# Two-layer transformer trunk: delta-rule recurrence, forget-gated attention, two gated feed-forward blocks

A Trainium2 kernel in Tile, and a series of changes to it. Each change is traced through the code, then its result is given.

The kernel emits its work from Python generators: `main` streams weight columns and projections, and spawned tasks such as `attention`, `values` and `forget` interleave with it by named signals. The function `product` takes each fp32 operand as a high and a low part and adds three matmuls per contraction step in PSUM, whose banks have the tags prj, mid, sm and ob. In the attention layer `forget` builds a prefix sum per token and head, `crow` carries it through DRAM, and each pair's `nck` tile adds it to scores that have queries on partitions and keys on columns. `attention` writes normalised weights into `pp`, and `values` transposes them through mid, multiplies by `vt` into one bank `o_ps[0]` and finally splits that bank into `oT[pr]`. Tile slots bound how far tasks run ahead: tag b has 20, tag w 8, sm and mid 2 each, ob 1.

## The inputs

The reference program's inputs, by name, type and shape:

~~~text
x: float32 [1, 512, 1024]
pre_mix_norm: float32 [2, 1024]
post_mix_norm: float32 [2, 1024]
pre_ffn_norm: float32 [2, 1024]
post_ffn_norm: float32 [2, 1024]
w_ffn_in: float32 [2, 1024, 5632]
w_ffn_out: float32 [2, 2816, 1024]
gdn_w_in: float32 [1, 1024, 4112]
gdn_conv: float32 [1, 4, 3072]
gdn_a_log: float32 [1, 8]
gdn_dt_bias: float32 [1, 8]
gdn_out_norm: float32 [1, 128]
gdn_w_out: float32 [1, 1024, 1024]
kv_norm: float32 [1024]
w_kv: float32 [1024, 2064]
b_forget: float32 [16]
fox_w_q: float32 [1, 1024, 1024]
fox_w_o: float32 [1, 1024, 1024]
~~~

## The kernel

This version passes the check below. Parts that the changes do not touch are left out, as marked.

~~~python
from contextlib import ExitStack, nullcontext
import numpy as np
import concourse.bass as bass
import concourse.tile as tile
from concourse import mybir
from concourse._compat import with_exitstack
F32 = mybir.dt.float32
F32R = mybir.dt.float32r
BF16 = mybir.dt.bfloat16
AF = mybir.ActivationFunctionType
ALU = mybir.AluOpType
AX = mybir.AxisListType
P = 128
T = 512
D = 1024
KT = D // P
NC = T // P
GH = 8
FH = 16
DFF = 2816
FT = DFF // P
EPS = 1e-6
NEG = -1e30
# ... lines 24 to 41 left out
):
    nc = tc.nc
    PE, DVE, ACT, POOL = nc.tensor, nc.vector, nc.scalar, nc.gpsimd
    def pool(name, bufs=1, **kw):
        return ctx.enter_context(tc.tile_pool(name=name, bufs=bufs, **kw))
# ... lines 47 to 56 left out
    def nm(s):
        counter[0] += 1
        return f"{s}_{counter[0]}"
    def t2(tag, bufs, dt=F32, p=None):
        return (p or kpool).tile([P, T], dt, tag=tag, bufs=bufs, name=nm(tag))
    def a_tile():
        return t2("a", 8, p=apool)
    def w_tile():
        return t2("w", 8)
    def h_pair():
        return hpool.tile([P, 2, T], F32R, tag="h", bufs=8, name=nm("h"))
    def b_pair(dt=F32R):
        return bpool.tile([P, 2, T], dt, tag="b", bufs=20, name=nm("b"))
    def small(shape, tag, bufs, dt=F32):
        return spool.tile(shape, dt, tag=tag, bufs=bufs, name=nm(tag))
    def bank(tag, bufs):
        return psum.tile([P, T], F32, tag=tag, bufs=bufs, name=nm(tag))
    def prj():
        return bank("prj", 3)
    def mid():
        return bank("mid", 2)
    def sm():
        return bank("sm", 2)
    def obank():
        return bank("ob", 1)
    def f(ap):
        return ap.bitcast(F32)
    def ck(c, n=P):
        return slice(c * n, (c + 1) * n)
    cst_sb = const.tile([P, 2, P], F32, name="cst_sb")
    ident, U = (cst_sb[:, i] for i in range(2))
    cst_w = w_tile()
    SL, negm = (cst_w[:, ck(i)] for i in range(2))
    gains_sb = const.tile([P, gains.shape[1]], F32, name="gains_sb")
    heads_sb = const.tile([P, 32], F32, name="heads_sb")
    conv_sb = const.tile([P, 24, 4], F32, name="conv_sb")
    def gain(i, kt):
        return gains_sb[:, i * KT + kt : i * KT + kt + 1]
    PRE_MIX, POST_MIX, PRE_FFN, POST_FFN, KVN = 0, 2, 4, 6, 8
    onorm = gains_sb[:, 9 * KT : 9 * KT + 1]
    identb = const.tile([P, P], BF16, name="identb")
    negb = const.tile([P, P], BF16, name="negb")
    SLR = const.tile([P, P], F32R, name="SLR")
    ones = const.tile([P, P], F32, name="ones")
    mhalf = const.tile([P, NC], F32, name="mhalf")
    phalf = const.tile([P, NC], F32, name="phalf")
    junk0 = const.tile([P, 1], F32, name="junk0")
# ... lines 104 to 106 left out
    def signal(name, after=0.0):
        signals[name] = now[0] + after
    def spawn(gen, prio=0.0):
        tasks.append([prio, len(tasks), now[0], gen, ()])
    def run():
        live = tasks
# ... lines 113 to 142 left out
    class Line:
        def __init__(self, eng, last=None):
            self.eng, self.last = eng, last
        def __getattr__(self, op):
            def emit(*args, **kw):
                with tc.issue_after(self.last.ins) if self.last else nullcontext():
                    self.last = getattr(self.eng, op)(*args, **kw)
                return self.last
            return emit
# ... lines 152 to 160 left out
    def land(pieces=1):
        i = len(landed)
        src, n, _, cols, _ = seq[i]
        t = wpool.tile([P, KT, P], F32, tag="wf", bufs=4, name=nm("wf"))
        landed.append(t)
        step = n // pieces
        return [lambda k=k: nc.sync.dma_start(out=t[:, k : k + step, :cols], in_=src[:, k : k + step])
                for k in range(0, n, step)]
    def halve(pieces=1, act=ACT, dve=None):
# ... lines 170 to 172 left out
        hi = wpool.tile([P, KT, P], F32R, tag="wh", bufs=4, name=nm("wh"))
        if not thin:
            lo = wpool.tile([P, KT, P], F32R, tag="wl", bufs=4, name=nm("wl"))
# ... lines 176 to 181 left out
        def piece(k):
            a, h, l = (w[:, k : k + step, :cols] for w in (t, hi, lo))
            act.activation(h, a, AF.Copy)
            (dve or eng).tensor_tensor(out=l, in0=a, in1=f(h), op=ALU.subtract)
        return [lambda k=k: piece(k) for k in range(0, n, step)]
    def unit():
        i = used[0]
        used[0] += 1
        while len(landed) < min(i + 5, len(seq)):
            for go in land():
                go()
        while len(ready) < min(i + 3, len(seq)):
            for go in halve():
                go()
        w = ready[i]
        ready[i] = None
        return w
    MM = 0.216
    def product(ps, w, k, xp, first, last, tok=slice(0, T)):
        hi, lo = w
        (pe_w if first else PE).matmul(ps, lhsT=hi[:, k], rhs=xp[:, 0, tok], start=first, stop=False)
        PE.matmul(ps, lhsT=lo[:, k], rhs=xp[:, 0, tok], start=False, stop=False)
        mm = PE.matmul(ps, lhsT=hi[:, k], rhs=xp[:, 1, tok], start=False, stop=last)
        if last:
            pe_w.last = mm
    def thin_product(ps, w, k, xp):
        for i in range(2):
            PE.matmul(ps[0:32], lhsT=w[:, k], rhs=xp[:, i], start=k == 0 and i == 0, stop=k == KT - 1 and i == 1)
    def products(ps, w, h, n=KT, first=True, last=True, tok=slice(0, T)):
        for k in range(n):
            product(ps, w, k, h[k], first and k == 0, last and k == n - 1, tok)
            if k % 2 == 1 or k == n - 1:
                yield (6 * MM * (tok.stop - tok.start) / T, 0.0)
    def split(pair, src):
        ACT.activation(pair[:, 0], src, AF.Copy)
        DVE.tensor_tensor(out=pair[:, 1], in0=src, in1=f(pair[:, 0]), op=ALU.subtract)
    HALF = (slice(0, T // 2), slice(T // 2, T))
    def accumulate(acc, src, k, tok, act=ACT, dve=DVE):
        sq = w_tile() if k else acc
        act.activation(sq[:, tok], src, AF.Square)
        if k:
            dve.tensor_tensor(out=acc[:, tok], in0=acc[:, tok], in1=sq[:, tok], op=ALU.add)
    def token_sums(ps, src, chunks):
        for i, c in enumerate(chunks):
            mm = PE.matmul(ps[:, c : c + 1], lhsT=src[:, ck(c)], rhs=ones[:, 0:1], start=True, stop=True)
            if i == 0:
                tc.keep_in_program_order(mm)
    def token_rsqrt(acc, tok, r, out_ps):
        cs = range(tok.start // P, tok.stop // P)
        sl = slice(cs[0], cs[-1] + 1)
# ... lines 232 to 243 left out
    def halves_of(x, k, sets, hs, tok, act=ACT, dve=DVE):
        for (g, _), h in zip(sets, hs):
            hi, lo, src = h[k][:, 0, tok], h[k][:, 1, tok], x[k][:, tok]
            act.activation(hi, src, AF.Copy, scale=gain(g, k))
            dve.scalar_tensor_tensor(out=lo, in0=src, scalar=gain(g, k), in1=f(hi), op0=ALU.mult, op1=ALU.subtract)
    class Norm:
        def __init__(self, name, sets):
            self.name, self.sets = name, sets
            self.h = [[alloc() for _ in range(KT)] for _, alloc in sets]
            self.acc, self.rs, self.r = w_tile(), w_tile(), small([P, NC], "tokn", 2)
        def factor(self, i, tok):
            ps = mid()
            yield from token_rsqrt(self.acc, tok, self.r, ps)
            ACT.activation(self.rs[:, tok], ps[:, tok], AF.Copy)
            signal(f"{self.name}.rs{i}", 0.8)
    def finish(x, mix, acc, g, tok):
        r = small([P, NC], "tokp", 2)
        ps = mid()
        yield (0.0, 1.0)
        yield from token_rsqrt(acc, tok, r, ps)
        rs = w_tile()
        ACT.activation(rs[:, tok], ps[:, tok], AF.Copy)
        for k in range(KT):
            m, xk = mix[k][:, tok], x[k][:, tok]
            if k in (0, 4):
                dve_e.scalar_tensor_tensor(out=m, in0=m, scalar=gain(g, k), in1=ps[:, tok], op0=ALU.mult, op1=ALU.mult)
                dve_e.tensor_tensor(out=xk, in0=m, in1=xk, op=ALU.add)
            else:
                pool_e.tensor_tensor(out=m, in0=m, in1=rs[:, tok], op=ALU.mult)
                dve_e.scalar_tensor_tensor(out=xk, in0=m, scalar=gain(g, k), in1=xk, op0=ALU.mult, op1=ALU.add)
            nc.sync.dma_start(out=out[:, k, tok], in_=xk)
            yield (0.0, 0.7)
    def boundary(i, x, mix, acc, g, norm):
        tok = HALF[i]
        r = small([P, NC], "tokp", 2)
        ps = mid()
        yield (0.0, 1.2)
        yield from token_rsqrt(acc, tok, r, ps)
        rs = w_tile()
        ACT.activation(rs[:, tok], ps[:, tok], AF.Copy)
        for k in range(KT):
            m = mix[k][:, tok]
            pool_b.tensor_tensor(out=m, in0=m, in1=rs[:, tok], op=ALU.mult)
        for k in range(KT + 1):
            if k < KT:
                m, xk = mix[k][:, tok], x[k][:, tok]
                dve_b.scalar_tensor_tensor(out=xk, in0=m, scalar=gain(g, k), in1=xk, op0=ALU.mult, op1=ALU.add)
            if k > 0:
                halves_of(x, k - 1, norm.sets[:1], norm.h[:1], tok, act_b, dve_b)
            yield (0.0, 0.8)
        signal(f"{norm.name}.h{i}", 0.5)
        if i == 1:
            for j in range(2):
                spawn(statistics(j, x, norm), -2)
    def statistics(i, x, norm):
        tok = HALF[i]
        yield (0.0, 3.0)
# ... lines 301 to 310 left out
    def mix_tiles():
        pairs = [b_pair(F32) for _ in range(KT // 2)]
        return [pairs[o // 2][:, o % 2] for o in range(KT)]
    def parts(n):
        return [range(k, min(k + KT, n)) for k in range(0, n, KT)]
    def out_products(ops, g, wait, x, norm_of, mix=None, last=False):
        norm = None
        added = mix is not None
        mix = mix or mix_tiles()
        acc = w_tile()
        def evac(o, ps, tok):
            if added:
                (dve_e if last else DVE).tensor_tensor(
                    out=mix[o][:, tok], in0=ps[:, tok], in1=mix[o][:, tok], op=ALU.add)
                accumulate(acc, mix[o][:, tok], o, tok)
            else:
                accumulate(acc, ps[:, tok], o, tok)
                ACT.activation(mix[o][:, tok], ps[:, tok], AF.Copy)
        full = slice(0, T)
        nk = len(ops)
        early = 0
        if wait:
            early = 3
            ws = [unit() for _ in range(early)]
            pss = [prj() for _ in range(early)]
            for w, ps in zip(ws, pss):
                yield from products(ps, w, ops, KT - 1, True, False)
            yield wait
            for o, (w, ps) in enumerate(zip(ws, pss)):
                product(ps, w, KT - 1, ops[KT - 1], False, True)
                evac(o, ps, full)
                yield (3 * MM, 0.0)
        for o in range(early, KT - TAIL):
            ps = prj()
            for r in parts(nk):
                yield from products(ps, unit(), ops[r[0] :], len(r), r[0] == 0, r[-1] == nk - 1)
            evac(o, ps, full)
        if last:
            ws = [unit() for _ in range(TAIL)]
            for tok in HALF:
                for j, w in enumerate(ws):
                    o = KT - TAIL + j
                    ps = prj()
                    yield from products(ps[:, tok], w, ops, nk, tok=tok)
                    with tc.high_priority():
                        evac(o, ps, tok)
                spawn(finish(x(), mix, acc, g, tok), -3)
            return None
        for i, tok in enumerate(HALF):
            for o in range(KT - TAIL, KT):
                ps = prj()
                for r in parts(nk):
                    yield from products(ps[:, tok], unit(), ops[r[0] :], len(r), r[0] == 0, r[-1] == nk - 1, tok)
                with tc.high_priority():
                    evac(o, ps, tok)
            if i == 0:
                norm = norm_of()
            spawn(boundary(i, x(), mix, acc, g, norm), -3)
        return norm
    TAIL = 3
    def add(w, eng, n=KT, cols=P, thin=False):
        seq.append((w, n, eng, cols, thin))
    def out_units(w, k0, nk, eng, tail=True, last=False):
        def one(o, e=None):
            for r in parts(nk):
                add(w[o][:, k0 + r[0] : k0 + r[-1] + 1], e or eng(), len(r))
        for o in range(KT - TAIL if tail else KT):
            one(o)
        if tail:
            for _ in HALF[: 1 if last else 2]:
                for o in range(KT - TAIL, KT):
                    one(o, DVE)
    def first_units(norm, n=3):
        ws = [unit() for _ in range(n)]
        pss = [prj() for _ in range(n)]
        for i, tok in enumerate(HALF):
            yield (f"{norm.name}.h{i}",)
            for k in range(KT):
                for w, ps in zip(ws, pss):
                    product(ps[:, tok], w, k, norm.h[0][k], k == 0, k == KT - 1, tok)
                yield (9 * MM / 2, 0.0)
        return set_aside(pss)
    def set_aside(pss):
        raw = [b_pair(F32) for _ in range((len(pss) + 1) // 2)]
        raw = [raw[i // 2][:, i % 2] for i in range(len(pss))]
        for t, ps in zip(raw, pss):
            ACT.activation(t, ps, AF.Copy)
        return raw
    def softplus_parts(dst, src, tmp, act=ACT, dve=DVE):
        relu, e, z, z2 = (tmp() for _ in range(4))
        dve.tensor_scalar(out=relu, in0=src, scalar1=0.0, scalar2=None, op0=ALU.max)
        dve.scalar_tensor_tensor(out=e, in0=relu, scalar=-2.0, in1=src, op0=ALU.mult, op1=ALU.add)
        act.activation(e, e, AF.Exp)
        dve.tensor_scalar(out=z, in0=e, scalar1=2.0, scalar2=None, op0=ALU.add)
        dve.reciprocal(out=z, in_=z)
        dve.tensor_tensor(out=z, in0=z, in1=e, op=ALU.mult)
        dve.tensor_tensor(out=z2, in0=z, in1=z, op=ALU.mult)
        dve.tensor_scalar(out=e, in0=z2, scalar1=1.0 / 19.0, scalar2=None, op0=ALU.mult)
        for n in (17, 15, 13, 11, 9, 7, 5, 3):
            dve.scalar_tensor_tensor(out=e, in0=e, scalar=1.0 / n, in1=z2, op0=ALU.add, op1=ALU.mult)
        dve.scalar_tensor_tensor(out=e, in0=e, scalar=1.0, in1=z, op0=ALU.add, op1=ALU.mult)
        dve.scalar_tensor_tensor(out=dst, in0=e, scalar=2.0, in1=relu, op0=ALU.mult, op1=ALU.add)
    def token_logits(ps, norm, dst, n=2):
        rows = w_tile()
        m = n * 16
        DVE.tensor_tensor(out=rows[0:m], in0=ps[0:m], in1=norm.rs[0:m], op=ALU.mult)
# ... lines 417 to 425 left out
    def sc(name, dt=F32):
        return const.tile([P, NC, GH], dt, name=name)
# ... lines 428 to 431 left out
    def blocks():
        return b_pair(F32).rearrange("p a (b c) -> p (a b) c", c=32)
# ... lines 434 to 462 left out
        def steps(hd):
            u2 = b_pair()
            for i, (part, eng) in enumerate(((ghi, DVE), (glr, POOL))):
                eng.tensor_tensor(
                    out=u2[:, i].rearrange("p (c t) -> p c t", t=P), in0=Ub,
                    in1=f(part)[:, :, hd : hd + 1].broadcast_to([P, NC, P]), op=ALU.mult,
                )
            return u2
# ... lines 471 to 484 left out
    def scaled(ps, rs):
        raw = a_tile()
        DVE.tensor_tensor(out=raw, in0=ps, in1=rs, op=ALU.mult)
        return raw
    def conv_taps(raw, i, dst, dve=DVE):
        ACT.activation(dst, raw, AF.Copy, scale=conv_sb[:, i, 3:4])
        for s in (1, 2, 3):
            dve.scalar_tensor_tensor(
                out=dst[:, s:], in0=raw[:, : T - s], scalar=conv_sb[:, i, 3 - s : 4 - s], in1=dst[:, s:],
                op0=ALU.mult, op1=ALU.add,
            )
    def k_post(hd, ps, rs):
        kT = KA[hd // 2][0][:, hd % 2]
        AT = KA[hd // 2][1][:, hd % 2]
# ... lines 499 to 524 left out
        for b in range(4):
            rows = slice(b * 32, b * 32 + 32)
            src = AT[rows].rearrange("p (c t) -> p c t", t=P)[:, :, b * 32 : b * 32 + 32]
            dst = diag[0][rows, hd * 4 : hd * 4 + 4]
            if b % 2:
                DVE.tensor_copy(dst, src)
            else:
                ACT.activation(dst, src, AF.Copy)
        yield (1.3, 0.0)
        signal(f"A{hd}", 3.0)
    def inverse():
# ... lines 536 to 542 left out
        for s in range(31):
            n, m = 31 - s, s + 1
            pr = small([P, 256], "pr", 1)[:, : n * m].rearrange("p (n m) -> p n m", m=m)
            DVE.tensor_tensor(
                out=pr, in0=A_l[:, s, s + 1 :].unsqueeze(2).broadcast_to([P, n, m]),
                in1=Tl[:, s : s + 1, 0:m].broadcast_to([P, n, m]), op=ALU.mult,
            )
            DVE.tensor_tensor(out=Tl[:, s + 1 :, 0:m], in0=Tl[:, s + 1 :, 0:m], in1=pr, op=ALU.subtract)
            yield (0.0, 0.3 + n * m * 0.0025)
        TTd = blocks()
        DVE.transpose(TTd.rearrange("p g c -> p c g"), Tl)
        Td = blocks()
        DVE.transpose(Td.rearrange("p g s -> p s g"), Tl.rearrange("p c s -> p s c"))
        yield (0.0, 2.0)
        for q in range(4):
            spawn(merge(q, TTd, Td), -1)
    def merge(q, TTd, Td):
        if q:
            yield (f"o{2 * q - 2}",)
        tn = a_tile().rearrange("p (c s) -> p c s", s=64)
        POOL.memset(tn[0:32, :, 32:64], 0.0)
        AT2 = KA[q][1].rearrange("p h (c t) -> p (h c) t", t=P)
        gs = slice(q * 8, q * 8 + 8)
        for b in range(4):
            rows = slice(b * 32, b * 32 + 32)
            DVE.tensor_copy(AT2[rows, :, b * 32 : b * 32 + 32], TTd[rows, gs])
            if b < 3:
                o = 32 if b == 1 else 0
                ACT.activation(tn[rows, :, o : o + 32], Td[rows, gs], AF.Copy)
        yield (0.0, 1.8)
        X = w_tile().rearrange("p (g s) -> p g s", s=64)
        ps = mid().rearrange("p (g s) -> p g s", s=64)
        for g8 in range(8):
            for p0 in (0, 64):
                PE.matmul(ps[p0 + 32 : p0 + 64, g8, 0:32], lhsT=AT2[p0 : p0 + 32, g8, p0 + 32 : p0 + 64],
                          rhs=tn[p0 : p0 + 32, g8, 0:32], start=True, stop=True)
        for p0 in (0, 64):
            DVE.tensor_copy(X[p0 + 32 : p0 + 64, :, 0:32], ps[p0 + 32 : p0 + 64, :, 0:32])
        yield (1.0, 1.2)
        ps = mid().rearrange("p (g s) -> p g s", s=64)
        for g8 in range(8):
            for p0 in (0, 64):
                PE.matmul(ps[p0 : p0 + 32, g8, 0:32], lhsT=X[p0 + 32 : p0 + 64, g8, 0:32],
                          rhs=AT2[p0 + 32 : p0 + 64, g8, p0 + 32 : p0 + 64], start=True, stop=True)
            PE.matmul(ps[32:64, g8, 0:32], lhsT=AT2[32:64, g8, 32:64], rhs=X[32:64, g8, 0:32], start=True, stop=True)
        for p0 in (0, 64):
            ACT.activation(AT2[p0 : p0 + 32, :, p0 + 32 : p0 + 64], ps[p0 : p0 + 32, :, 0:32], AF.Copy, scale=-1.0)
        ACT.activation(tn[32:64, :, 0:32], ps[32:64, :, 0:32], AF.Copy, scale=-1.0)
        yield (1.3, 1.8)
        ps = mid().rearrange("p (g s) -> p g s", s=64)
        for g8 in range(8):
            PE.matmul(ps[64:128, g8], lhsT=AT2[0:64, g8, 64:128], rhs=tn[0:64, g8], start=True, stop=True)
        X = w_tile().rearrange("p (g s) -> p g s", s=64)
        DVE.tensor_copy(X[64:128], ps[64:128])
        yield (1.0, 1.0)
        ps = mid().rearrange("p (g s) -> p g s", s=64)
        for g8 in range(8):
            PE.matmul(ps[0:64, g8], lhsT=X[64:128, g8], rhs=AT2[64:128, g8, 64:128], start=True, stop=True)
        ACT.activation(AT2[0:64, :, 64:128], ps[0:64], AF.Copy, scale=-1.0)
        yield (1.0, 0.0)
        signal(f"T{q}", 1.2)
    Q, V, Z = {}, {}, []
# ... lines 605 to 639 left out
    def z_post(hd, ps, rs):
        if hd % 2 == 0:
            Z.append(b_pair(F32))
        zs = Z[hd // 2][:, hd % 2]
        DVE.tensor_tensor(out=zs, in0=ps, in1=rs, op=ALU.mult)
        ACT.activation(zs, zs, AF.Silu)
        signal(f"z{hd}", 2.0)
    def recurrence(hd):
# ... lines 648 to 663 left out
        S = None
        for c in range(NC):
# ... lines 666 to 699 left out
            S = S2
# ... lines 701 to 721 left out
    def ffn_main(x, layer, norm, norm_of, last=False):
        h = norm.h[0]
        acts = []
        held = {}
        mix = None
        def done(j, ps):
            if j % 2 == 0:
                s = w_tile()
                DVE.tensor_tensor(out=s, in0=ps, in1=norm.rs, op=ALU.mult)
                ACT.activation(s, s, AF.Silu)
                held[0] = s
            else:
                u = w_tile()
                DVE.tensor_tensor(out=u, in0=ps, in1=norm.rs, op=ALU.mult)
                DVE.tensor_tensor(out=u, in0=u, in1=held[0], op=ALU.mult)
                a = b_pair()
                split(a, u)
                acts.append(a)
        raw = yield from first_units(norm)
        wait = f"{norm.name}.rs1"
        todo = list(enumerate(raw))
        for j in range(len(raw), 2 * F1):
            ps = obank() if j == len(raw) else prj()
            yield from products(ps, unit(), h)
            todo.append((j, ps))
            if j < len(raw) + 2 and signals.get(wait, 1e9) > now[0]:
                continue
            yield (wait,)
            for e in todo:
                done(*e)
            todo = []
        mix = mix_tiles()
        for o in range(KT):
            ps = prj()
            for r in parts(F1):
                yield from products(ps, unit(), [acts[k] for k in r], len(r), r[0] == 0, r[-1] == F1 - 1)
            ACT.activation(mix[o], ps, AF.Copy)
        del acts[:]
        for j in range(2 * F1, 2 * FT):
            ps = prj()
            yield from products(ps, unit(), h)
            done(j, ps)
        return (yield from out_products(acts, POST_FFN + layer, (), lambda: x, norm_of, mix, last))
    spf = const.tile([P, NC, FH], F32, name="spf")
    oT = [None] * (FH // 2)
    K, Qf, Vf = {}, {}, {}
    crow = [None]
    def forget(ps, norm):
        fl = small([P, NC, FH], "fl", 2)
        yield from token_logits(ps, norm, fl)
        DVE.scalar_tensor_tensor(
            out=fl, in0=fl, scalar=-1.0, in1=heads_sb[:, 16:32].unsqueeze(1).broadcast_to([P, NC, FH]),
            op0=ALU.mult, op1=ALU.subtract,
        )
        softplus_parts(spf, fl, lambda: small([P, NC, FH], "sp2", 4))
        yield (0.0, 5.0)
        ps = sm()
        for c in range(NC):
            PE.matmul(ps[:, ck(c, 16)], lhsT=U, rhs=spf[:, c], start=True, stop=c == 0)
            for j in range(c):
                PE.matmul(ps[:, ck(c, 16)], lhsT=ones, rhs=spf[:, j], start=False, stop=j == c - 1)
        ncum = small([P, NC, FH], "fl", 2)
        DVE.tensor_copy(ncum.rearrange("p c h -> p (c h)"), ps[:, : NC * FH])
        yield (1.3, 0.6)
        ps = mid()
        for c in range(NC):
            PE.transpose(ps[0:FH, ck(c)], ncum[:, c], ident)
        rows = w_tile()[0:FH]
        ACT.activation(rows, ps[0:FH], AF.Copy)
        crow[0] = dram.tile([FH, T], F32, name="crow")
        nc.sync.dma_start(out=crow[0], in_=rows)
        yield (0.43, 0.0)
        signal("crow", 2.0)
    HEAD = (slice(0, 64), slice(64, 128))
    def fk_post(pr, ps, rs):
        kf = w_tile()
        DVE.tensor_tensor(out=kf, in0=ps, in1=rs, op=ALU.mult)
        kk = b_pair()
        kl = kpool.tile([P, T], F32R, tag="w", bufs=8, name=nm("kl"))
        for j in range(2):
            ACT.activation(kk[HEAD[j], j], kf[HEAD[j]], AF.Copy)
            ACT.activation(kk[HEAD[1 - j], j], kf[HEAD[j]], AF.Copy)
            DVE.tensor_tensor(out=kl[HEAD[j]], in0=kf[HEAD[j]], in1=f(kk[HEAD[j], j]), op=ALU.subtract)
        K[pr] = (kk, kl)
        signal(f"fk{pr}", 4.0)
    def fq_post(pr, ps, rs):
        qf = w_tile()
        DVE.scalar_tensor_tensor(out=qf, in0=ps, scalar=0.125, in1=rs, op0=ALU.mult, op1=ALU.mult)
        qq = b_pair()
        for j in range(2):
            ACT.activation(qq[HEAD[j], j], qf[HEAD[j]], AF.Copy)
            DVE.tensor_tensor(out=qq[HEAD[1 - j], j], in0=qf[HEAD[j]], in1=f(qq[HEAD[j], j]), op=ALU.subtract)
        Qf[pr] = qq
        signal(f"fq{pr}", 3.5)
    def fv_post(pr, ps, rs):
        vf = w_tile()
        DVE.tensor_tensor(out=vf, in0=ps, in1=rs, op=ALU.mult)
        yield (0.0, 1.5)
        ps = mid()
        for c in range(NC):
            PE.transpose(ps[:, ck(c)], vf[:, ck(c)], ident)
        vt = w_tile()
        ACT.activation(vt, ps, AF.Copy)
        Vf[pr] = vt
        yield (0.43, 0.0)
        signal(f"fv{pr}", 1.0)
    def attention(pr):
        yield ("crow",)
        nck = b_pair(F32)
        nc.sync.dma_start(out=nck, in_=crow[0][2 * pr : 2 * pr + 2].unsqueeze(0).broadcast_to([P, 2, T]))
        yield (f"fk{pr}", f"fq{pr}") + ((f"as{pr - 1}",) if pr else ())
        kk, kl = K[pr]
        qq = Qf[pr]
        o_ps = [None]
        for i in range(NC):
            n = (i + 1) * P
            pp = b_pair(F32)
            m = small([P, 8], "m", 4)
            pss = [sm(), sm()]
            for j in range(2):
                PE.matmul(pss[j][:, :n], lhsT=qq[:, j, ck(i)], rhs=kk[:, j, :n], start=True, stop=False)
                PE.matmul(pss[j][:, :n], lhsT=qq[HEAD[j], j, ck(i)], rhs=kl[HEAD[j], :n], start=False, stop=False)
                PE.matmul(pss[j][:, ck(i)], lhsT=negb, rhs=identb, start=False, stop=True)
                DVE.tensor_tensor_reduce(
                    out=pp[:, j, :n], in0=pss[j][:, :n], in1=nck[:, j, :n], scale=1.0, scalar=-3e38,
                    op0=ALU.add, op1=ALU.max, accum_out=m[:, j : j + 1],
                )
                DVE.tensor_scalar(out=m[:, 2 + j : 3 + j], in0=m[:, j : j + 1], scalar1=-1.0, scalar2=None, op0=ALU.mult)
                ACT.activation(pp[:, j, :n], pp[:, j, :n], AF.Exp, bias=m[:, 2 + j : 3 + j], accum_out=m[:, 4 + j : 5 + j])
                DVE.reciprocal(out=m[:, 6 + j : 7 + j], in_=m[:, 4 + j : 5 + j])
                DVE.tensor_scalar(out=pp[:, j, :n], in0=pp[:, j, :n], scalar1=m[:, 6 + j : 7 + j], scalar2=None, op0=ALU.mult)
            spawn(values(pr, i, pp, o_ps), -1)
            yield (2 * (2 * n * 0.00042 + 0.06), 0.5 + 0.0025 * n)
        signal(f"as{pr}")
    def values(pr, i, pp, o_ps):
        n = (i + 1) * P
        yield (0.0, 2.5 + 0.006 * n)
        yield (f"fv{pr}",) + ((f"av{pr - 1}",) if pr and i == 0 else ()) + ((f"av{pr}.{i - 1}",) if i else ())
        vt = Vf[pr]
        if i == 0:
            o_ps[0] = obank()
        pT = b_pair(F32)
        for j in range(2):
            ps = mid()
            for b in range(i + 1):
                PE.transpose(ps[:, ck(b)], pp[:, j, ck(b)], ident)
            if j == 0:
                ACT.activation(pT[:, j, :n], ps[:, :n], AF.Copy)
            else:
                DVE.tensor_copy(pT[:, j, :n], ps[:, :n])
        yield (2 * n * 0.00084, 0.8 + n * 0.001)
        for b in range(i + 1):
            for j in range(2):
                PE.matmul(o_ps[0][64 * j : 64 * j + 64, ck(i)], lhsT=vt[:, b * P + 64 * j : b * P + 64 * j + 64],
                          rhs=pT[:, j, ck(b)], start=b == 0, stop=b == i)
        yield (2 * n * 0.001, 0.0)
        signal(f"av{pr}.{i}")
        if i == NC - 1:
            op = b_pair()
            split(op, o_ps[0])
            oT[pr] = op
            signal(f"av{pr}", 1.2)
            signal(f"oT{pr}", 2.0)
    phase = [0]
    def eng():
        phase[0] += 1
        return POOL if phase[0] % 3 == 0 else DVE
    def eng_mix():
        phase[0] += 1
        return DVE if phase[0] % 3 == 0 else POOL
    for hd in range(GH):
        add(w_gdn[8 + hd], DVE if hd < 3 else eng())
        if hd == 0:
            add(w_small[0], DVE, cols=16)
# ... lines 896 to 900 left out
    out_units(w_gdn_out, 0, KT, eng)
    def ffn_units(layer, last=False):
        for i in range(2):
            for j in range(2 * F1 * i, 2 * (FT if i else F1)):
                add(w_ffn_in[layer, j], DVE if j < 4 else eng())
            out_units(w_ffn_out[layer], F1 * i, FT - F1 if i else F1, eng, i == 1, last)
    ffn_units(0)
    QF = 6
    for pr in range(FH // 2):
        if pr < QF:
            add(w_q[pr], DVE)
        if pr == QF - 1:
            add(w_small[1], DVE, cols=16, thin=True)
            for i in range(QF):
                add(w_kv[i], eng_mix())
# ... lines 916 to 919 left out
    out_units(w_o, 0, KT, eng)
    ffn_units(1, True)
    def main():
        nc.gpsimd.dma_start(out=gains_sb, in_=gains)
        x0 = [a_tile() for _ in range(KT)]
        loads = [lambda k=k: nc.sync.dma_start(out=x0[k], in_=xT[:, k]) for k in range(KT)]
        first, logits, second = land(2), land(), land()
        for go in (loads[0], first[0], loads[1], first[1], loads[2], *logits, *loads[3:], *second):
            go()
        nc.gpsimd.dma_start(out=cst_sb, in_=cst[:, 0:2])
        nc.gpsimd.dma_start(out=cst_w[:, 0 : 2 * P].rearrange("p (a b) -> p a b", b=P), in_=cst[:, 2:4])
        nc.gpsimd.dma_start(out=heads_sb, in_=heads)
        nc.gpsimd.dma_start(out=conv_sb, in_=conv)
        DVE.memset(ones, 1.0)
        DVE.memset(mhalf, -0.5)
        DVE.memset(phalf, 0.5)
        ACT.activation(junk0, phalf[:, 0:1], AF.Exp)
        warm = mid()
        for _ in range(11):
            pe_w.matmul(warm[:, 0:P], lhsT=ones, rhs=ones, start=True, stop=True)
        n0 = Norm("n0", [(PRE_MIX, h_pair)])
        full = slice(0, T)
        first, logits = halve(2, act_s, dve_s), halve(1, act_s, dve_s)
        for k in range(KT + 2):
            if k < KT:
                halves_of(x0, k, n0.sets, n0.h, full, act_s, dve_s)
            if k < 2:
                first[k]()
            else:
                accumulate(n0.acc, x0[k - 2], k - 2, full, act_s, dve_s)
            if k == 2:
                logits[0]()
        dve_s.tensor_copy(identb, ident)
        dve_s.tensor_copy(negb, negm)
        dve_s.tensor_copy(SLR, SL)
        act_g.last, dve_g.last = act_s.last, dve_s.last
        now[0] = 6.0
        def first_factor():
            yield (0.0, 9.0)
            yield from n0.factor(0, full)
        spawn(first_factor(), -4)
        diag.append(blocks())
        h = n0.h[0]
        spawn(inverse(), -1)
        for hd in range(GH):
            if hd % 2 == 0:
                KA.append((b_pair(F32), b_pair(F32)))
            ps = prj()
            if hd == 0:
                ws, pb = [unit(), unit()], prj()
                for k in range(KT):
                    product(ps, ws[0], k, h[k], k == 0, k == KT - 1)
                    product(pb[:16], ws[1], k, h[k], k == 0, k == KT - 1)
                    yield (6 * MM, 0.0)
                spawn(gates(pb, n0), -3)
            else:
                yield from products(ps, unit(), h)
            spawn(k_post(hd, ps, n0.rs), -2)
        for hd in range(GH):
            ps = prj()
            yield from products(ps, unit(), h)
            z_post(hd, ps, n0.rs)
        for hd in range(GH):
            if hd >= 2:
                yield (f"o{hd - 2}",)
            for post in (q_post, v_post):
                ps = prj()
                yield from products(ps, unit(), h)
                spawn(post(hd, ps, n0.rs), -2)
            spawn(recurrence(hd), -1.5)
        x = []
        def reload():
            for k in range(KT):
                t = a_tile()
                nc.scalar.dma_start(out=t, in_=xT[:, k])
                x.append(t)
        yield tuple(f"og{i}" for i in range(GH - 1))
        def get_x():
            if not x:
                reload()
            return x
        n1 = yield from out_products(
            og, POST_MIX, (f"og{GH - 1}",), get_x, lambda: Norm("n1", [(PRE_FFN, h_pair)])
        )
        n2 = yield from ffn_main(x, 0, n1, lambda: Norm("n2", [(PRE_MIX + 1, h_pair), (KVN, b_pair)]))
        qs = yield from first_units(n2)
        pss = [obank(), prj(), prj()]
        for ps in pss:
            yield from products(ps, unit(), n2.h[0])
        qs += set_aside(pss)
        def queries():
            yield ("n2.rs1", "n2.g0", "n2.g1")
            for pr, t in enumerate(qs):
                fq_post(pr, t, n2.rs)
                yield (0.0, 2.0)
        spawn(queries(), -1)
        yield ("n2.g0", "n2.g1")
        ps = prj()
        w = unit()
        for k in range(KT):
            thin_product(ps, w, k, n2.h[1][k])
            yield (2 * MM, 0.0)
        spawn(forget(ps, n2), -3)
        for pr in range(FH // 2):
            if pr >= QF:
                ps = prj()
                yield from products(ps, unit(), n2.h[0])
                fq_post(pr, ps, n2.rs)
            ps = prj()
            yield from products(ps, unit(), n2.h[1])
            fk_post(pr, ps, n2.rs)
            spawn(attention(pr), -1.5)
            ps = prj()
            yield from products(ps, unit(), n2.h[1])
            spawn(fv_post(pr, ps, n2.rs), -2)
        yield tuple(f"oT{i}" for i in range(FH // 2 - 1))
        n3 = yield from out_products(
            oT, POST_MIX + 1, (f"oT{FH // 2 - 1}",), lambda: x, lambda: Norm("n3", [(PRE_FFN + 1, h_pair)])
        )
        yield from ffn_main(x, 1, n3, lambda: None, last=True)
    spawn(main(), 9)
    run()
def layout(x, pre_mix_norm, post_mix_norm, pre_ffn_norm, post_ffn_norm, w_ffn_in, w_ffn_out, gdn_w_in, gdn_conv,
           gdn_a_log, gdn_dt_bias, gdn_out_norm, gdn_w_out, kv_norm, w_kv, b_forget, fox_w_q, fox_w_o):
    c = np.ascontiguousarray
    def cols(w):
        k, m = w.shape
        return c(w.reshape(k // P, P, m // P, P).transpose(2, 1, 0, 3))
    def parts(v):
        return v.reshape(-1, P).T
    def rep(v):
        return np.broadcast_to(v[None], (P, v.shape[0]))
    gains = [parts(a[i]) for a in (pre_mix_norm, post_mix_norm, pre_ffn_norm, post_ffn_norm) for i in range(2)]
    gains += [parts(kv_norm), parts(gdn_out_norm[0])]
    s, t = np.meshgrid(np.arange(P), np.arange(P), indexing="ij")
    cst = np.stack([s == t, s <= t, s > t, np.where(s > t, NEG, 0.0)]).astype(np.float32).transpose(1, 0, 2)
    small = np.stack([gdn_w_in[0][:, 4 * D :], w_kv[:, 2 * D :]])
    ffn_in = []
    for w in w_ffn_in:
        b = cols(w)
        ffn_in.append(np.stack([b[:FT], b[FT:]], 1).reshape(2 * FT, P, KT, P))
    return {
        "xT": c(x[0].T.reshape(KT, P, T).transpose(1, 0, 2)),
        "gains": c(np.concatenate(gains, 1)),
        "cst": c(cst),
        "conv": c(gdn_conv[0].T.reshape(24, P, 4).transpose(1, 0, 2)),
        "heads": c(np.concatenate([rep(gdn_a_log[0]), rep(gdn_dt_bias[0]), rep(b_forget)], 1)),
        "w_small": c(small.reshape(2, KT, P, 16).transpose(0, 2, 1, 3)),
        "w_gdn": cols(gdn_w_in[0][:, : 4 * D]),
        "w_gdn_out": cols(gdn_w_out[0]),
        "w_ffn_in": c(np.stack(ffn_in)),
        "w_ffn_out": c(np.stack([cols(w) for w in w_ffn_out])),
        "w_kv": cols(w_kv[:, : 2 * D]),
        "w_q": cols(fox_w_q[0]),
        "w_o": cols(fox_w_o[0]),
    }
def program(arrays):
    import concourse.bacc as bacc
    nc = bacc.Bacc("TRN2", target_bir_lowering=False, num_devices=1)
    args = [
        nc.dram_tensor(f"in_{n}_dram", a.shape, mybir.dt.from_np(a.dtype), kind="ExternalInput").ap()
        for n, a in arrays.items()
    ]
    args.append(nc.dram_tensor("out_0_dram", (P, KT, T), F32, kind="ExternalOutput").ap())
    with tile.TileContext(nc) as tc:
        trunk(tc, *args)
    return nc
def kernel(**inputs):
    from concourse.bass_utils import run_bass_kernel_spmd
    arrays = layout(**{n: np.asarray(a) for n, a in inputs.items()})
    nc = program(arrays)
    r = run_bass_kernel_spmd(nc, [{f"in_{n}_dram": a for n, a in arrays.items()}], core_ids=[0])
    got = r.results[0]["out_0_dram"]
    return np.ascontiguousarray(got.transpose(2, 1, 0).reshape(1, T, D))
~~~

## The check

Each version is built for the chip and then run in the instruction-level simulator with its race detector on. The run must end, and the outputs must be finite and agree with the reference within bounds. A version can fail by a data race (a PSUM bank conflict among them), a semaphore race, a deadlock, NaN or inf, wrong values, a read of memory that it has not written, or a refusal by the build. The simulator fills memory that was never written with NaN and refuses most reads of bytes that still belong to an earlier tile. Tile gives a tile its slot at its first write; tiles of one tag take their slots in the order in which the code first writes them, while other ready work may be reordered; a deadlock over slots is found when the kernel is built.

## Change 1, to the kernel above

~~~diff
--- before.py
+++ after.py
@@ -86,7 +86,8 @@
     cst_sb = const.tile([P, 2, P], F32, name="cst_sb")
     ident, U = (cst_sb[:, i] for i in range(2))
     cst_w = w_tile()
-    SL, negm = (cst_w[:, ck(i)] for i in range(2))
+    SL = cst_w[:, 0:P]
+    negm = const.tile([P, P], F32, name="negm")
     gains_sb = const.tile([P, gains.shape[1]], F32, name="gains_sb")
     heads_sb = const.tile([P, 32], F32, name="heads_sb")
     conv_sb = const.tile([P, 24, 4], F32, name="conv_sb")
@@ -776,10 +777,10 @@
         softplus_parts(spf, fl, lambda: small([P, NC, FH], "sp2", 4))
         yield (0.0, 5.0)
         ps = sm()
-        for c in range(NC):
-            PE.matmul(ps[:, ck(c, 16)], lhsT=U, rhs=spf[:, c], start=True, stop=c == 0)
-            for j in range(c):
-                PE.matmul(ps[:, ck(c, 16)], lhsT=ones, rhs=spf[:, j], start=False, stop=j == c - 1)
+        PE.matmul(ps[:, : NC * FH], lhsT=U, rhs=spf.rearrange("p c h -> p (c h)"), start=True, stop=False)
+        for c in range(NC - 1):
+            PE.matmul(ps[:, (c + 1) * FH : NC * FH], lhsT=ones, rhs=spf[:, c : c + 1].broadcast_to([P, NC - 1 - c, FH]),
+                      start=False, stop=c == NC - 2)
         ncum = small([P, NC, FH], "fl", 2)
         DVE.tensor_copy(ncum.rearrange("p c h -> p (c h)"), ps[:, : NC * FH])
         yield (1.3, 0.6)
@@ -833,15 +834,17 @@
         kk, kl = K[pr]
         qq = Qf[pr]
         o_ps = [None]
-        for i in range(NC):
+        for i in reversed(range(NC)):
             n = (i + 1) * P
+            DVE.tensor_tensor(
+                out=nck[:, :, ck(i)], in0=nck[:, :, ck(i)], in1=negm.unsqueeze(1).broadcast_to([P, 2, P]), op=ALU.add
+            )
             pp = b_pair(F32)
             m = small([P, 8], "m", 4)
             pss = [sm(), sm()]
             for j in range(2):
                 PE.matmul(pss[j][:, :n], lhsT=qq[:, j, ck(i)], rhs=kk[:, j, :n], start=True, stop=False)
-                PE.matmul(pss[j][:, :n], lhsT=qq[HEAD[j], j, ck(i)], rhs=kl[HEAD[j], :n], start=False, stop=False)
-                PE.matmul(pss[j][:, ck(i)], lhsT=negb, rhs=identb, start=False, stop=True)
+                PE.matmul(pss[j][:, :n], lhsT=qq[HEAD[j], j, ck(i)], rhs=kl[HEAD[j], :n], start=False, stop=True)
                 DVE.tensor_tensor_reduce(
                     out=pp[:, j, :n], in0=pss[j][:, :n], in1=nck[:, j, :n], scale=1.0, scalar=-3e38,
                     op0=ALU.add, op1=ALU.max, accum_out=m[:, j : j + 1],
@@ -856,9 +859,9 @@
     def values(pr, i, pp, o_ps):
         n = (i + 1) * P
         yield (0.0, 2.5 + 0.006 * n)
-        yield (f"fv{pr}",) + ((f"av{pr - 1}",) if pr and i == 0 else ()) + ((f"av{pr}.{i - 1}",) if i else ())
+        yield (f"fv{pr}",) + ((f"av{pr - 1}",) if pr and i == NC - 1 else ()) + ((f"av{pr}.{i + 1}",) if i < NC - 1 else ())
         vt = Vf[pr]
-        if i == 0:
+        if i == NC - 1:
             o_ps[0] = obank()
         pT = b_pair(F32)
         for j in range(2):
@@ -876,7 +879,7 @@
                           rhs=pT[:, j, ck(b)], start=b == 0, stop=b == i)
         yield (2 * n * 0.001, 0.0)
         signal(f"av{pr}.{i}")
-        if i == NC - 1:
+        if i == 0:
             op = b_pair()
             split(op, o_ps[0])
             oT[pr] = op
@@ -927,7 +930,8 @@
         for go in (loads[0], first[0], loads[1], first[1], loads[2], *logits, *loads[3:], *second):
             go()
         nc.gpsimd.dma_start(out=cst_sb, in_=cst[:, 0:2])
-        nc.gpsimd.dma_start(out=cst_w[:, 0 : 2 * P].rearrange("p (a b) -> p a b", b=P), in_=cst[:, 2:4])
+        nc.gpsimd.dma_start(out=SL, in_=cst[:, 2])
+        nc.gpsimd.dma_start(out=negm, in_=cst[:, 3])
         nc.gpsimd.dma_start(out=heads_sb, in_=heads)
         nc.gpsimd.dma_start(out=conv_sb, in_=conv)
         DVE.memset(ones, 1.0)
~~~

The change masks later keys by adding negm, now its own const tile, into nck, drops the negb matmul, runs attention's chunks in descending order and merges the matmuls in forget. Two things are to be checked: whether negm, added untransposed with queries on partitions, holds NEG exactly where the key follows the query, and whether spf's broadcast matmuls add every earlier chunk's total once.

Plane 3 of cst is `np.where(s > t, NEG, 0.0)`, with s on partitions and t on columns. Scores use `lhsT=qq[:, j, ck(i)]`, so `pss[j]` and `nck` have queries on partitions and keys on columns. The old matmul, `lhsT=negb, rhs=identb`, delivered negm[key, query], which is NEG where the key follows. `in1=negm.unsqueeze(1)` now adds negm[query, key], which is NEG where the query follows the key. In a diagonal block query 0 keeps all 128 keys, 127 of them later than itself, and query 127 keeps key 127 alone.

In `forget`, the U matmul fills columns 0 to 63 with prefixes inside each chunk. The ones matmuls for c = 0, 1, 2 add to columns 16, 32 and 48 onward, so chunk 3 receives totals 0, 1 and 2 once each. This place holds.

The key equal to its query always survives, so every softmax stays finite. With the negb matmul gone nothing hides later keys in the diagonal block, and attention mixes future tokens while dropping visible ones.

Verdict: it gives wrong values.

Result: the version gave wrong values.

~~~text
output 0 (1, 512, 1024): relative error 7.123e-01 (under 2e-2 is asked for); farthest at (0, 353, 558): -0.9365063905715942 for 7.143852233886719
~~~

## Change 2, to the kernel above

~~~diff
--- before.py
+++ after.py
@@ -86,7 +86,8 @@
     cst_sb = const.tile([P, 2, P], F32, name="cst_sb")
     ident, U = (cst_sb[:, i] for i in range(2))
     cst_w = w_tile()
-    SL, negm = (cst_w[:, ck(i)] for i in range(2))
+    SL = cst_w[:, 0:P]
+    negm = const.tile([P, P], F32, name="negm")
     gains_sb = const.tile([P, gains.shape[1]], F32, name="gains_sb")
     heads_sb = const.tile([P, 32], F32, name="heads_sb")
     conv_sb = const.tile([P, 24, 4], F32, name="conv_sb")
@@ -833,8 +834,11 @@
         kk, kl = K[pr]
         qq = Qf[pr]
         o_ps = [None]
-        for i in range(NC):
+        for i in reversed(range(NC)):
             n = (i + 1) * P
+            DVE.tensor_tensor(
+                out=nck[:, :, ck(i)], in0=nck[:, :, ck(i)], in1=negm.unsqueeze(1).broadcast_to([P, 2, P]), op=ALU.add
+            )
             pp = b_pair(F32)
             m = small([P, 8], "m", 4)
             pss = [sm(), sm()]
@@ -856,9 +860,9 @@
     def values(pr, i, pp, o_ps):
         n = (i + 1) * P
         yield (0.0, 2.5 + 0.006 * n)
-        yield (f"fv{pr}",) + ((f"av{pr - 1}",) if pr and i == 0 else ()) + ((f"av{pr}.{i - 1}",) if i else ())
+        yield (f"fv{pr}",) + ((f"av{pr - 1}",) if pr and i == NC - 1 else ()) + ((f"av{pr}.{i + 1}",) if i < NC - 1 else ())
         vt = Vf[pr]
-        if i == 0:
+        if i == NC - 1:
             o_ps[0] = obank()
         pT = b_pair(F32)
         for j in range(2):
@@ -927,7 +931,8 @@
         for go in (loads[0], first[0], loads[1], first[1], loads[2], *logits, *loads[3:], *second):
             go()
         nc.gpsimd.dma_start(out=cst_sb, in_=cst[:, 0:2])
-        nc.gpsimd.dma_start(out=cst_w[:, 0 : 2 * P].rearrange("p (a b) -> p a b", b=P), in_=cst[:, 2:4])
+        nc.gpsimd.dma_start(out=SL, in_=cst[:, 2])
+        nc.gpsimd.dma_start(out=negm, in_=cst[:, 3])
         nc.gpsimd.dma_start(out=heads_sb, in_=heads)
         nc.gpsimd.dma_start(out=conv_sb, in_=conv)
         DVE.memset(ones, 1.0)
~~~

The change adds negm into nck beside the existing negb matmul, moves negm to a const tile, and runs attention and values from the last chunk to the first. Two things are to be checked: whether all four column chunks of o_ps[0] are written when split reads it under i == NC - 1, and whether negm as added spares every key that a query may see.

Chunk 3 of a pair waits for `fv{pr}` and, past pair 0, `av{pr - 1}`; chunks 2, 1 and 0 each wait for `av{pr}.{i + 1}`. So `values` goes 3, 2, 1, 0, and chunk 3 takes `o_ps[0] = obank()`. Its matmuls write `ck(i)`, columns 384 to 511. In that same call `if i == NC - 1:` holds, and `split(op, o_ps[0])` reads all 512 columns. Columns 0 to 383 have no writer in this tile yet. Tag ob has one bank, last filled through the `obank()` in `pss = [obank(), prj(), prj()]`, so pair 0's split reads bytes that still belong to that tile. A chip would return stale query projections.

The mask is a second fault. negm holds NEG for s > t with queries on partitions, so it hides earlier keys while `lhsT=negb, rhs=identb` hides later ones. Only the diagonal key survives in a diagonal block. That shows only when outputs are compared, after pair 0's refused read.

Verdict: it reads memory that it has not written, or goes out of bounds.

Result: the version read memory that it had not written, or went out of bounds.

~~~text
RuntimeError: Attempt to read data for psum tensor ob_1279_6953 (id: 358) accessed memory that's potentially conflicting with
  - ob_1194_6476 (line 73, id: 336)
~~~

## Change 3, to the kernel above

~~~diff
--- before.py
+++ after.py
@@ -1003,7 +1003,7 @@
         )
         n2 = yield from ffn_main(x, 0, n1, lambda: Norm("n2", [(PRE_MIX + 1, h_pair), (KVN, b_pair)]))
         qs = yield from first_units(n2)
-        pss = [obank(), prj(), prj()]
+        pss = [prj(), obank(), prj()]
         for ps in pss:
             yield from products(ps, unit(), n2.h[0])
         qs += set_aside(pss)
@@ -1052,7 +1052,7 @@
     gains = [parts(a[i]) for a in (pre_mix_norm, post_mix_norm, pre_ffn_norm, post_ffn_norm) for i in range(2)]
     gains += [parts(kv_norm), parts(gdn_out_norm[0])]
     s, t = np.meshgrid(np.arange(P), np.arange(P), indexing="ij")
-    cst = np.stack([s == t, s <= t, s > t, np.where(s > t, NEG, 0.0)]).astype(np.float32).transpose(1, 0, 2)
+    cst = np.stack([s == t, s <= t, s > t, np.where(s > t, NEG, 0.0), np.where(s < t, NEG, 0.0)]).astype(np.float32).transpose(1, 0, 2)
     small = np.stack([gdn_w_in[0][:, 4 * D :], w_kv[:, 2 * D :]])
     ffn_in = []
     for w in w_ffn_in:
~~~

The change takes the obank second instead of first among the three banks after first_units(n2), and appends a fifth matrix to cst that the kernel does not load. Two things are to be checked: whether pss in its new order still gives qs the projections in pair order with every bank freed in time, and whether cst[:, 0:2] and cst[:, 2:4] still select the same matrices.

`for ps in pss` hands the next three `unit()` weights to list positions 0, 1 and 2, and `set_aside(pss)` copies in the same list order. The bank behind a position does not enter into it, so `enumerate(qs)` in `queries` still meets the pairs in weight order. `first_units` leaves all three prj banks full. The two new prj tiles need two of them back, and the `ACT.activation(t, ps, AF.Copy)` calls of its own `set_aside` stand earlier in the code and read finished products. Tag ob's previous tile, from `ps = obank() if j == len(raw) else prj()`, was read by `done` in `ffn_main`; its next one, in `values`, comes after this copy. The sequence of b tiles is unchanged.

`np.stack` puts the new matrix last, and `transpose(1, 0, 2)` makes the matrix index axis 1. Indices 0 to 3 keep their planes, so `cst[:, 0:2]` is still identity and U, and `cst[:, 2:4]` is SL and negm. The DRAM tensor is declared from `a.shape`, so the longer row pitch is known to both loads.

Verdict: it passes the check.

Result: the version passed the check.

## Change 4, to the kernel above

~~~diff
--- before.py
+++ after.py
@@ -776,10 +776,10 @@
         softplus_parts(spf, fl, lambda: small([P, NC, FH], "sp2", 4))
         yield (0.0, 5.0)
         ps = sm()
-        for c in range(NC):
-            PE.matmul(ps[:, ck(c, 16)], lhsT=U, rhs=spf[:, c], start=True, stop=c == 0)
-            for j in range(c):
-                PE.matmul(ps[:, ck(c, 16)], lhsT=ones, rhs=spf[:, j], start=False, stop=j == c - 1)
+        PE.matmul(ps[:, : NC * FH], lhsT=U, rhs=spf.rearrange("p c h -> p (c h)"), start=True, stop=False)
+        for c in range(NC - 1):
+            PE.matmul(ps[:, (c + 1) * FH : NC * FH], lhsT=ones, rhs=spf[:, c : c + 1].broadcast_to([P, NC - 1 - c, FH]),
+                      start=False, stop=c == NC - 2)
         ncum = small([P, NC, FH], "fl", 2)
         DVE.tensor_copy(ncum.rearrange("p c h -> p (c h)"), ps[:, : NC * FH])
         yield (1.3, 0.6)
~~~

The change replaces forget's per-chunk matmul groups with one U matmul over all 64 columns and three ones matmuls that add each chunk's total to all later chunks. Two things are to be checked: whether the broadcast of spf[:, c : c + 1] lines up with columns (c + 1) * FH onward, and whether the narrower start=False matmuls accumulate onto what the first matmul wrote in ps.

`spf` is [P, NC, FH], so `rearrange("p c h -> p (c h)")` puts chunk c, head h at column 16c + h. The U matmul writes columns 0 to 63 with each chunk's own prefix. For c = 0, 1, 2 the moving operand is `spf[:, c : c + 1]` repeated 3, 2 and 1 times, 48, 32 and 16 columns, and the output starts at 16, 32 and 48. Every repeat spans 16 heads, so head h lands on head h. Chunk 1 gains total 0, chunk 2 totals 0 and 1, chunk 3 totals 0, 1 and 2, each once.

`ps` is one sm bank, and 64 fp32 columns fit its 512. `start=True` stands only on the first matmul, which sets the written-bits of all 64 columns. The Trainium skill's page "PSUM — Partial Sum Buffer" states that a matmul without the first flag adds where the bit is set, and that the last flag changes nothing. So the three narrower matmuls add, and on a chip columns 0 to 15 need no stop of their own. `DVE.tensor_copy` into `ncum` reads the bank afterwards.

Verdict: it passes the check.

Result: the version passed the check.

## Change 5, on top of change 4

~~~diff
--- before.py
+++ after.py
@@ -87,6 +87,7 @@
     ident, U = (cst_sb[:, i] for i in range(2))
     cst_w = w_tile()
     SL, negm = (cst_w[:, ck(i)] for i in range(2))
+    future = const.tile([P, P], F32, name="future")
     gains_sb = const.tile([P, gains.shape[1]], F32, name="gains_sb")
     heads_sb = const.tile([P, 32], F32, name="heads_sb")
     conv_sb = const.tile([P, 24, 4], F32, name="conv_sb")
@@ -833,15 +834,17 @@
         kk, kl = K[pr]
         qq = Qf[pr]
         o_ps = [None]
-        for i in range(NC):
+        for i in reversed(range(NC)):
             n = (i + 1) * P
+            DVE.tensor_tensor(
+                out=nck[:, :, ck(i)], in0=nck[:, :, ck(i)], in1=future.unsqueeze(1).broadcast_to([P, 2, P]), op=ALU.add
+            )
             pp = b_pair(F32)
             m = small([P, 8], "m", 4)
             pss = [sm(), sm()]
             for j in range(2):
                 PE.matmul(pss[j][:, :n], lhsT=qq[:, j, ck(i)], rhs=kk[:, j, :n], start=True, stop=False)
-                PE.matmul(pss[j][:, :n], lhsT=qq[HEAD[j], j, ck(i)], rhs=kl[HEAD[j], :n], start=False, stop=False)
-                PE.matmul(pss[j][:, ck(i)], lhsT=negb, rhs=identb, start=False, stop=True)
+                PE.matmul(pss[j][:, :n], lhsT=qq[HEAD[j], j, ck(i)], rhs=kl[HEAD[j], :n], start=False, stop=True)
                 DVE.tensor_tensor_reduce(
                     out=pp[:, j, :n], in0=pss[j][:, :n], in1=nck[:, j, :n], scale=1.0, scalar=-3e38,
                     op0=ALU.add, op1=ALU.max, accum_out=m[:, j : j + 1],
@@ -856,9 +859,9 @@
     def values(pr, i, pp, o_ps):
         n = (i + 1) * P
         yield (0.0, 2.5 + 0.006 * n)
-        yield (f"fv{pr}",) + ((f"av{pr - 1}",) if pr and i == 0 else ()) + ((f"av{pr}.{i - 1}",) if i else ())
+        yield (f"fv{pr}",) + ((f"av{pr - 1}",) if pr and i == NC - 1 else ()) + ((f"av{pr}.{i + 1}",) if i < NC - 1 else ())
         vt = Vf[pr]
-        if i == 0:
+        if i == NC - 1:
             o_ps[0] = obank()
         pT = b_pair(F32)
         for j in range(2):
@@ -876,7 +879,7 @@
                           rhs=pT[:, j, ck(b)], start=b == 0, stop=b == i)
         yield (2 * n * 0.001, 0.0)
         signal(f"av{pr}.{i}")
-        if i == NC - 1:
+        if i == 0:
             op = b_pair()
             split(op, o_ps[0])
             oT[pr] = op
@@ -930,6 +933,7 @@
         nc.gpsimd.dma_start(out=cst_w[:, 0 : 2 * P].rearrange("p (a b) -> p a b", b=P), in_=cst[:, 2:4])
         nc.gpsimd.dma_start(out=heads_sb, in_=heads)
         nc.gpsimd.dma_start(out=conv_sb, in_=conv)
+        nc.gpsimd.dma_start(out=future, in_=cst[:, 4])
         DVE.memset(ones, 1.0)
         DVE.memset(mhalf, -0.5)
         DVE.memset(phalf, 0.5)
@@ -1052,7 +1056,7 @@
     gains = [parts(a[i]) for a in (pre_mix_norm, post_mix_norm, pre_ffn_norm, post_ffn_norm) for i in range(2)]
     gains += [parts(kv_norm), parts(gdn_out_norm[0])]
     s, t = np.meshgrid(np.arange(P), np.arange(P), indexing="ij")
-    cst = np.stack([s == t, s <= t, s > t, np.where(s > t, NEG, 0.0)]).astype(np.float32).transpose(1, 0, 2)
+    cst = np.stack([s == t, s <= t, s > t, np.where(s > t, NEG, 0.0), np.where(s < t, NEG, 0.0)]).astype(np.float32).transpose(1, 0, 2)
     small = np.stack([gdn_w_in[0][:, 4 * D :], w_kv[:, 2 * D :]])
     ffn_in = []
     for w in w_ffn_in:
~~~

The change replaces the negb matmul with a new future mask added into nck, and runs attention and values from the last chunk to the first. Two things are to be checked: whether future holds NEG exactly where the key follows the query and each nck chunk is masked once before use, and whether o_ps[0] is allocated before its first chunk and complete at split.

`np.where(s < t, NEG, 0.0)` is plane 4 of cst, loaded by `in_=cst[:, 4]`. Scores have queries on partitions through `lhsT=qq[:, j, ck(i)]` and keys on columns, so `future` is NEG exactly where key t exceeds query s. `unsqueeze(1).broadcast_to([P, 2, P])` covers both heads of `nck`. Each pair loads its own `nck`, and iteration i adds the mask to `ck(i)` before `tensor_tensor_reduce` reads columns up to n = 128(i + 1). Going 3, 2, 1, 0, an iteration meets its earlier blocks still unmasked and never reads a masked later one. The group now closes with `stop=True` on the kl matmul.

In `values`, chunk 3 waits for `av{pr - 1}` past pair 0 and takes `o_ps[0] = obank()`. Chunks 2, 1, 0 wait for `av{pr}.3`, `av{pr}.2`, `av{pr}.1`, so each finds the bank allocated. The four chunks write columns 384, 256, 128 and 0 onward, both 64-partition halves each. At `if i == 0:` all 512 columns are written, `split` reads them, and only then is `av{pr}` signalled for the next pair. In tag b, `values` follows attention's order: pp 3, written first, is read and freed first, and chunk 0's scores are the last readers of the pair's qq and kk, whose slots then come free for pp 0 and the pT tiles.

Verdict: it passes the check.

Result: the version passed the check.

## Change 6, to the kernel above

~~~diff
--- before.py
+++ after.py
@@ -876,7 +876,7 @@
                           rhs=pT[:, j, ck(b)], start=b == 0, stop=b == i)
         yield (2 * n * 0.001, 0.0)
         signal(f"av{pr}.{i}")
-        if i == NC - 1:
+        if i == 0:
             op = b_pair()
             split(op, o_ps[0])
             oT[pr] = op
~~~

The change moves the closing branch of values, which splits o_ps[0] into oT[pr] and signals av{pr} and oT{pr}, from the last chunk to chunk 0, leaving the chunk order ascending. Two things are to be checked: whether every column of o_ps[0] has been written when split reads it, and whether av{pr} and oT{pr} are signalled only after the pair's last use of that bank.

`values` still ascends: chunk 0 takes `o_ps[0] = obank()`, and chunks 1, 2, 3 wait for `av{pr}.{i - 1}`. In chunk 0, n is 128 and b runs over 0 alone, so two matmuls write `ck(0)`, columns 0 to 127, for j = 0 and 1. The same call then meets `if i == 0:` and `split(op, o_ps[0])`, whose ACT copy and DVE subtract read [P, T], 512 columns. Columns 128 to 511 belong to chunks 1 to 3, whose matmuls come later in the code. Tag ob has one bank, and the tile before pair 0's was the `obank()` in `pss = [obank(), prj(), prj()]`, written over its full width. Pair 0's split reads 384 columns that are still that tile's. A chip would copy those stale projections into `oT[0]`.

The second place is broken too. `av{pr}` and `oT{pr}` are signalled with three chunks still to write the bank, so nothing in `values` holds chunk 0 of the next pair behind them. That concerns pair 1 onward; the unwritten read already stands in pair 0's first chunk.

Verdict: it reads memory that it has not written, or goes out of bounds.

Result: the version read memory that it had not written, or went out of bounds.

~~~text
RuntimeError: Attempt to read data for psum tensor ob_1271_6917 (id: 357) accessed memory that's potentially conflicting with
  - ob_1194_6474 (line 73, id: 336)
~~~
